# A change to a kernel

A Trainium2 kernel in raw Bass. Each change is traced through the code before it is run; then its result is given, and at the end why.

## The inputs

From the reference program:

~~~python
D_MODEL = 1024
BATCH = 1
SEQ = 512
DEPTH = 2
DEC_BATCH = 8
DEC_SEQ = 8
PAST_LEN = 2048
PAGE_SIZE = 128
N_MIXERS = 2
N_ATTN_LAYERS = (DEPTH + 1) // 2
N_GLA_LAYERS = DEPTH // 2
EPS = 1e-6
WINDOW = 128
HEAD_DIM = 64
N_HEADS = D_MODEL // HEAD_DIM
N_KV_HEADS = 4
GROUP = N_HEADS // N_KV_HEADS
Q_DIM = N_HEADS * HEAD_DIM
KV_DIM = N_KV_HEADS * HEAD_DIM
GLA_HEADS = 4
GLA_DK = D_MODEL // 2
GLA_DV = D_MODEL
GLA_DK_HEAD = GLA_DK // GLA_HEADS
GLA_DV_HEAD = GLA_DV // GLA_HEADS
GLA_GATE_RANK = 16
GLA_GATE_NORMALIZER = 16.0
GLA_CHUNK = 64
GLA_IN_DIM = 2 * GLA_DK + 2 * GLA_DV + GLA_GATE_RANK
D_FF = -(-(8 * D_MODEL) // (3 * 256)) * 256
kernel_name = 'swa_gla_hybrid_decode_step'
_drawn_inputs = setup_inputs
def setup_inputs(seed: int = 0) -> dict:
    key = jax.random.key(seed)
    ks = jax.random.split(key, 18)
    f32 = jnp.float32
    nrm = lambda k, shape, scale: jax.random.normal(k, shape, f32) * scale
    return {
        'x_prompt': nrm(ks[0], (BATCH, SEQ, D_MODEL), 1.0),
        'x_sample': nrm(ks[1], (DEC_BATCH, DEC_SEQ, D_MODEL), 1.0),
        'cache_k': nrm(ks[2], (N_ATTN_LAYERS, DEC_BATCH, WINDOW, N_KV_HEADS, HEAD_DIM), 1.0),
        'cache_v': nrm(ks[3], (N_ATTN_LAYERS, DEC_BATCH, WINDOW, N_KV_HEADS, HEAD_DIM), 1.0),
        'state_gla': nrm(ks[4], (N_GLA_LAYERS, DEC_BATCH, GLA_HEADS, GLA_DK_HEAD, GLA_DV_HEAD), 1.0),
        'norm_mix': 1.0 + nrm(ks[5], (DEPTH, D_MODEL), 0.05),
        'norm_ffn': 1.0 + nrm(ks[6], (DEPTH, D_MODEL), 0.05),
        'norm_final': 1.0 + nrm(ks[7], (D_MODEL,), 0.05),
        'w_attn_in': nrm(ks[8], (N_ATTN_LAYERS, D_MODEL, Q_DIM + 2 * KV_DIM), D_MODEL ** -0.5),
        'w_attn_out': nrm(ks[9], (N_ATTN_LAYERS, Q_DIM, D_MODEL), Q_DIM ** -0.5),
        'attn_sinks': nrm(ks[10], (N_ATTN_LAYERS, N_HEADS), 0.5),
        'w_gla_in': nrm(ks[11], (N_GLA_LAYERS, D_MODEL, GLA_IN_DIM), D_MODEL ** -0.5),
        'w_gla_gate_up': nrm(ks[12], (N_GLA_LAYERS, GLA_GATE_RANK, GLA_DK), GLA_GATE_RANK ** -0.5),
        'b_gla_gate': nrm(ks[13], (N_GLA_LAYERS, GLA_DK), 0.1),
        'gla_out_norm': 1.0 + nrm(ks[14], (N_GLA_LAYERS, GLA_DV_HEAD), 0.05),
        'w_gla_out': nrm(ks[15], (N_GLA_LAYERS, GLA_DV, D_MODEL), GLA_DV ** -0.5),
        'w_ffn_in': nrm(ks[16], (DEPTH, D_MODEL, 2 * D_FF), D_MODEL ** -0.5),
        'w_ffn_out': nrm(ks[17], (DEPTH, D_FF, D_MODEL), D_FF ** -0.5),
    }
def setup_inputs(seed=0):
    import zlib
    import numpy as np
    out = dict(_drawn_inputs(seed))
    spreads = {}
    factors = {}
    for name, (base, spread) in spreads.items():
        noise = np.random.default_rng([zlib.crc32(name.encode()), seed]).standard_normal(out[name].shape)
        drawn = base * np.exp(spread * noise) if base else spread * noise
        out[name] = __import__('jax').numpy.asarray(drawn.astype(out[name].dtype))
    for name, factor in factors.items():
        out[name] = (out[name] * factor).astype(out[name].dtype)
    return out
~~~

## The kernel

This version passes the check below. Parts that the changes do not touch are left out, as marked.

~~~python
from contextlib import ExitStack
import numpy as np
import concourse.bass as bass
from concourse import mybir
F32 = mybir.dt.float32
FR = mybir.dt.float32r
BF16 = mybir.dt.bfloat16
U8 = mybir.dt.uint8
WIDTH = {F32: 4, FR: 4, BF16: 2, U8: 1}
ALU = mybir.AluOpType
ACT = mybir.ActivationFunctionType
P = 128
D = 1024
KC = D // P
NP_TOK = 512
NB, NT = 8, 8
NS_TOK = NB * NT
N = NP_TOK + NS_TOK
H = N // 2
NQB = NP_TOK // P
TT = NQB + 1
WIN = 128
HD = 64
NKV, GRP = 4, 4
CTX = WIN + NT
GH, DK, DV = 4, 128, 256
CH = 64
NCH = NP_TOK // CH
FF = 2816
FC = FF // P
RANK = 16
EPS = 1e-6
NEG = -1.0e30
SLOPES = np.exp2(-8.0 * np.arange(1, NKV * GRP + 1, dtype=np.float32) / np.float32(NKV * GRP)).astype(np.float32)
B_V0, B_K, B_Q, B_O0 = 0, 2, 4, 12
B_F1 = [20, 121]
B_F2 = [64, 165]
# ... lines 38 to 50 stand in the diff
        self.value = {k: i + 1 for i, k in enumerate(keys)}
        self.seen = 0
    def __getitem__(self, key):
        return self.value[key]
    def one(self, *key):
        self.seen += 1
        key = key[0] if len(key) == 1 else key
        assert self.value[key] == self.seen, (key, self.value[key], self.seen)
        return 1
class Chain:
    def __init__(self, eng, sem):
        self.eng, self.sem, self.n = eng, sem, 0
    def link(self, ins):
        self.n += 1
        ins.then_inc(self.sem, 1)
        self.eng.wait_ge(self.sem, self.n)
# ... lines 67 to 85 left out
        for c, at in enumerate(parts):
# ... lines 87 to 90 left out
    for at, unit in zip(parts, units):
# ... lines 92 to 124 left out
def gla_scalar_events():
    out = [(w, 0) for w in ("abs", "exp", "ln", "e1", "e2", "ek", "dec", "e3")]
    for h in range(GH):
        n = h + 1 < GH
        out += ([("hi", h - 1)] if h else []) + ([(w, h + 1) for w in ("abs", "exp", "ln")] if n else [])
# ... lines 130 to 135 stand in the diff
    with ExitStack() as es:
        def sem(name):
            return es.enter_context(nc.semaphore(name))
        arena = es.enter_context(nc.sbuf_tensor("arena", [P, 212800], U8))
        here = [16512]
        def at(name, off, shape, dt=F32):
            return nc.alloc_sbuf_tensor_at(name, shape, dt, offset=off)
# ... lines 143 to 146 left out
        def sb(name, shape, dt=F32):
            return at(name, take(int(np.prod(shape[1:])) * WIDTH[dt]), shape, dt)
        x = sb("x", [P, KC, N])
        xhi = sb("xhi", [P, KC, N], FR)
        xlo = sb("xlo", [P, KC, N], FR)
        wst = sb("wst", [P, STAGE, 1024])
        whi = sb("whi", [P, RING, 1024], FR)
        wlo = sb("wlo", [P, RING, 1024], FR)
        acc = sb("acc", [P, N])
# ... lines 156 to 158 left out
        ident = sb("ident", [P, P])
        mean1 = sb("mean1", [P, P])
        gains = sb("gains", [P, 5, KC])
        rcol = sb("rcol", [P, 8])
        scol = sb("scol", [P, 8])
        epsz = sb("epsz", [P, 2])
        epsc, zero = epsz[:, 0:1], epsz[:, 1:2]
        sinkp = sb("sinkp", [P, 8, 2])
        sinks = sb("sinks", [P, 4])
        nm = sb("nm", [P, 2, 4])
        dn = sb("dn", [P, 2, 4])
        rd = sb("rd", [P, 2, 4])
        bm = sb("bm", [P, 2, NB])
# ... lines 172 to 178 stand in the diff
        hlo_at = take(FC * N * 4)
        hhi = at("hhi", hhi_at, [P, FC, N], FR)
        hlo = at("hlo", hlo_at, [P, FC, N], FR)
        tail = take(12480)
# ... lines 183 to 186 left out
        r1, r2 = hhi_at + KC * N * 4, hlo_at + KC * N * 4
# ... lines 188 to 191 left out
        bias = at("bias", r2, [P, 16, 256])
# ... lines 193 to 200 left out
        QK = at("QK", hlo_at, [P, KC, N])
        VG = at("VG", r1, [P, TT, D])
        q1 = at("q1", r1 + 20480, [P, N])
        k1 = at("k1", r1 + 22784, [P, N])
        q2 = at("q2", r1 + 25088, [P, N])
        k2 = at("k2", r1 + 27392, [P, N])
        ke = at("ke", r1 + 29696, [P, TT, P])
        bb = at("bb", r2, [P, 2, N])
        t1 = at("t1", r2 + 4608, [P, N])
# ... lines 210 to 223 stand in the diff
        junk = acc
        ps = es.enter_context(nc.psum_tensor("ps", [P, 8, 512], F32))
        s_x = [sem(f"x_loaded{c}") for c in range(KC)]
        s_gain = sem("gains_loaded")
# ... lines 228 to 230 left out
        s_glac = sem("gla_tables_loaded")
# ... lines 232 to 238 left out
        w_used = sem("blocks_done")
        x_new, sq_done, hi_done = sem("x_updated"), sem("squares_done"), sem("x_hi_done")
        acc_done, lo_done = sem("squares_added"), sem("x_lo_done")
        norm_mm, std_done, rbc_done = sem("norm_summed"), sem("rms_done"), sem("inv_rms_done")
        tile_read = Tally(sem("tile_read"), tiles_in_order())
        g_read, u_read = [sem("g_read0"), sem("g_read1")], [sem("u_read0"), sem("u_read1")]
        silu_done = [sem("silu_done0"), sem("silu_done1")]
        h_hi, h_lo = [sem("h_hi0"), sem("h_hi1")], [sem("h_lo0"), sem("h_lo1")]
        d_mul = [sem("down_scaled0"), sem("down_scaled1")]
        y_done, s_y = sem("y_done"), sem("y_stored")
        v_chain, a_chain = sem("vector_chain"), sem("scalar_chain")
        s_ktx = sem("new_keys_placed")
        sc_done, sm_done, ex_done, pr_done = sem("scores_done"), sem("scores_biased"), sem("exp_done"), sem("probs_done")
        pt_done, pt_read, pv_done = sem("probs_turned"), sem("probs_turned_copied"), sem("pv_done")
# ... lines 253 to 259 stand in the diff
        ga = Tally(sem("gla_scalar"), gla_scalar_events())
        v_read = Tally(sem("v_tiles_read"), [(part, t) for part in range(3) for t in range(TT)])
        block = es.enter_context(nc.Block())
        def split_of(n):
            return ((w_split, n + 1) if n < EARLY else (early_split, n + 1 - EARLY) if n < O_HALF
                    else (w_split, n + 1 - LATER))
# ... lines 266 to 272 left out
        def _(sp):
            w = io["w_blocks"]
            sp.dma_start(wst[:, 0, :], w[0]).then_inc(arrived[0], 16)
            for n in range(1, STAGE):
                if n == 2:
                    for c in range(2, KC):
                        sp.dma_start(x[:, c, :], io["x"][:, c, :]).then_inc(s_x[c], 16)
# ... lines 280 to 286 stand in the diff
            for b in range(4):
                r = slice(32 * b, 32 * b + 32)
                r0 = 64 * (b % 2)
                sp.dma_start(bm[r, :, :], io["bm"][r0:r0 + 32, b // 2::2, :]).then_inc(s_rows, 16)
                for gg in range(2):
                    h = slice(2 * gg, 2 * gg + 2)
                    sp.dma_start(sbias[r, h, :], io["sbias"][32 * gg:32 * gg + 32]).then_inc(s_rows, 16)
                    sp.dma_start(sinks[r, h], io["sinks"][32 * gg:32 * gg + 32]).then_inc(s_rows, 16)
            for n in range(STAGE, O_HALF + STAGE):
                sp.wait_ge(*split_of(n - STAGE))
# ... lines 297 to 348 left out
        def _(pe):
            mm = nc.tensor.matmul
            def three(out, stat, mov, start, stop):
                mm(out, stat[0], mov[0], start=start, stop=False)
                mm(out, stat[0], mov[1], start=False, stop=False)
                return mm(out, stat[1], mov[0], start=False, stop=stop)
# ... lines 355 to 367 left out
            def tile(n, b, src, before=None):
                pe.wait_ge(*split_of(n))
                if before is not None:
                    pe.wait_ge(tile_read.sem, tile_read[before])
                feature_block(b, n % RING, src, 0, KC, True, True).then_inc(w_used, 1)
            def norm_sums(k, b, columns):
                if k == 0:
                    pe.wait_ge(s_const, 16 * N_CONST)
                pe.wait_ge(acc_done, KC * (k + 1))
                for a in range(2):
                    ins = mm(ps[:, b + a, 0:H], mean1[:, :], acc[:, a * H:(a + 1) * H], start=True, stop=True)
# ... lines 379 to 386 stand in the diff
                for i in range(nblk):
                    n = n0 + i
                    pe.wait_ge(*split_of(n))
                    for c in range(per):
                        k = i * per + c
                        if fresh is not None:
                            pe.wait_ge(lo_done, KC * fresh + k + 1)
                        if k == norm_before:
                            norm_sums(fresh, 0, True)
                        w = slice(c * width, (c + 1) * width)
                        for t in range(TT):
                            m = min(P, N - t * P)
# ... lines 399 to 404 stand in the diff
            tile(B_K, 0, xs)
            pe.wait_ge(v_read.sem, v_read[0, 0])
            tile(B_K + 1, 2, xs)
            tile(B_Q, 0, xs, before=("K", 0))
            pe.wait_ge(v_read.sem, v_read[0, TT - 1])
            pe.wait_ge(tile_read.sem, tile_read["K", 1])
# ... lines 411 to 438 left out
            def turn(d, blk):
# ... lines 440 to 442 left out
                if STEPS[d][0] == "p":
                    for hd in range(2):
                        for kc in range(0 if 2 * STEPS[d][2] + blk else 1, 2):
                            ins = mm(ps[:, bank, (2 * hd + kc) * P:(2 * hd + kc + 1) * P],
                                     SC[:, 2 * blk + hd, kc * P:(kc + 1) * P], ident[:, :], start=True, stop=True,
                                     is_transpose=True)
# ... lines 449 to 542 left out
            def ffn(l):
# ... lines 544 to 556 left out
                def down(m, odd, first):
# ... lines 558 to 561 left out
                    for j, nch in enumerate((8, 8, 6)):
                        n = m * 3 + (B_F2[l] + j)
                        pe.wait_ge(w_split, n + (1 - LATER))
                        if first and not odd and j == 0:
                            pe.wait_ge(h_lo[l], FC - 1)
                        if first and not odd and j == 2:
                            pe.wait_ge(h_lo[l], FC)
                        feature_block(2 * odd, (B_F2[l] + 3 * odd + j) % RING, hs, 8 * j, nch, j == 0,
                                      j == 2).then_inc(w_used, 1)
                for m in range(2):
                    down(m, m, True)
                with pe.Fori(1, KC // 2) as r:
                    for odd in range(2):
# ... lines 575 to 594 stand in the diff
                if h + 1 < GH:
                    pe.wait_ge(gv.sem, gv["z", h + 1])
                else:
                    pe.wait_ge(gv.sem, gv["yt", h - 1])
                for t in range(NQB):
# ... lines 600 to 612 stand in the diff
                pe.wait_ge(gv.sem, gv["ats", h])
                for u, (b, c) in enumerate(((6, 0), (7, 1), (4, 4), (5, 5))):
                    for i in range(2):
                        r = slice(CH * (c % 2), CH * (c % 2) + CH)
                        ins = mm(ps[:, b, i * DV:(i + 1) * DV], ke[r, (c + 2 * i) // 2, :],
                                 VG[r, (c + 2 * i) // 2, h * DV:(h + 1) * DV], start=True, stop=True)
# ... lines 619 to 653 stand in the diff
                    for t in range(NQB):
                        ins = mm(ps[:, 6 + d, t * P:(t + 1) * P], og[:, t, d * P:(d + 1) * P], ident[:, :],
# ... lines 656 to 663 stand in the diff
            last_in = {0: ("q", 0), 2: ("k", 0)}
            blk = B_HEAD + 2
            def project_out(m, c0, c1):
                if c0 == 0:
                    pe.wait_ge(*split_of(B_O1 + m))
                    pe.wait_ge(tile_read.sem, tile_read[last_in[2 * m]])
                pe.wait_ge(gv.sem, gv["lo", (c1 - 1) // 2])
                ins = feature_block(2 * m, (B_O1 + m) % RING, hs, 0, KC, True, True, part=(c0, c1))
                if c1 == KC:
                    ins.then_inc(w_used, 1)
# ... lines 674 to 706 left out
        def _(dve):
            chain = Chain(dve, v_chain)
            tt, ts, stt = nc.vector.tensor_tensor, nc.vector.tensor_scalar, nc.vector.scalar_tensor_tensor
# ... lines 710 to 715 left out
            def prepare(k, m, first=False):
                if k < 4:
                    dve.wait_ge(hi_done, m + (KC * k + 1))
                    stt(chunk(xlo, m), chunk(x, m), gain(k, m), raw(chunk(xhi, m)), ALU.mult,
                        ALU.subtract).then_inc(lo_done, 1)
                dve.wait_ge(sq_done, m + (KC * k + 1))
                if first:
                    if k:
                        dve.wait_ge(norm_mm, k)
                    nc.vector.tensor_copy(acc[:, :], sq[:, :]).then_inc(acc_done, 1)
                else:
                    dve.wait_ge(acc_done, m + KC * k)
                    tt(acc[:, :], acc[:, :], sq[:, :], ALU.add).then_inc(acc_done, 1)
            def inv_rms(k, columns):
# ... lines 730 to 743 stand in the diff
                dve.wait_ge(w_used, n + 1)
                ins = (tt(dst, pair(b), halves(rbc), ALU.mult) if scale is None else
                       stt(dst, pair(b), scale, halves(rbc), ALU.mult, ALU.mult))
                ins.then_inc(tile_read.sem, tile_read.one(*key))
            dve.wait_ge(arrived[0], 16)
            chain.link(nc.vector.tensor_copy(whi[:, 0, :], wst[:, 0, :]))
            tt(wlo[:, 0, :], wst[:, 0, :], raw(whi[:, 0, :]), ALU.subtract).then_inc(w_split, 1)
# ... lines 751 to 829 left out
            def sample_views(t, bank):
                gg, bh = divmod(t, 2)
                src = ps[:, bank, 0:P].rearrange("p (b j k) -> p j b k", b=4, j=GRP)
                tok = slice(NP_TOK + 32 * bh, NP_TOK + 32 * bh + 32)
# ... lines 834 to 880 left out
            def ffn(l):
                k = 2 * l + 1
                inv_rms(k, False)
                def hidden(f, first):
                    dve.wait_ge(w_used, f * 2 + (B_F1[l] + 1))
                    if not first:
                        dve.wait_ge(silu_done[l], f)
                    tt(halves(gs), pair(0), halves(rbc), ALU.mult).then_inc(g_read[l], 1)
                    dve.wait_ge(w_used, f * 2 + (B_F1[l] + 2))
                    dve.wait_ge(silu_done[l], f + 1)
                    tt(halves(h32), pair(2), halves(sg), ALU.mult).then_inc(u_read[l], 1)
                    dve.wait_ge(h_hi[l], f + 1)
                    tt(chunk(hlo, f), h32[:, :], raw(chunk(hhi, f)), ALU.subtract).then_inc(h_lo[l], 1)
# ... lines 894 to 899 stand in the diff
                    dve.wait_ge(d_mul[l], m + 1)
                    tt(chunk(x, m), gs[:, :], chunk(x, m), ALU.add).then_inc(x_new, 1)
                    prepare(k + 1, m, first and not odd)
                for m in range(2):
                    down(m, m, True)
                with dve.Fori(1, KC // 2) as r:
# ... lines 906 to 922 stand in the diff
            def sample_view(t):
                return t[:, NP_TOK:N].rearrange("p (c k) -> p c k", k=NT)
            def sig(ins, key, h):
                ins.then_inc(gv.sem, gv.one(key, h))
            def gates(h):
                dve.wait_ge(gp.sem, gp["z", h])
                if h >= 2:
                    dve.wait_ge(gv.sem, gv["lo", h - 2])
                ts(halves(t1), pair(4), bgate[:, h:h + 1], None, ALU.add).then_inc(gv.sem, gv.one("z", h))
            def decay(h):
                dve.wait_ge(ga.sem, ga["ln", h])
                stt(t1[:, :], t1[:, :], 0.0, t2[:, :], ALU.min, ALU.subtract).then_inc(gv.sem, gv.one("la", h))
# ... lines 935 to 940 stand in the diff
                for view, k in ((prompt_view, CH), (sample_view, NT)):
                    ins = tt(view(t1), view(b), view(b)[:, :, k // 2:k // 2 + 1].to_broadcast([P, 8, k]), ALU.subtract)
                ins.then_inc(gv.sem, gv.one("d1", h))
                for view, k in ((prompt_view, CH), (sample_view, NT)):
                    ins = tt(view(t2), view(b)[:, :, k - 1:k].to_broadcast([P, 8, k]), view(b), ALU.subtract)
                ins.then_inc(gv.sem, gv.one("d2", h))
                dve.wait_ge(tile_read.sem, tile_read["k", h])
# ... lines 948 to 956 stand in the diff
            def read_block(key, n, b):
                kind, i = key
                if kind == "q":
                    read_tile(key, n, b, cols(QK, 2 * i), DK ** -0.5)
                elif kind == "k":
                    read_tile(key, n, b, cols(QK, 2 * i + 1))
                else:
                    if i:
                        dve.wait_ge(silr_done, i)
# ... lines 966 to 972 left out
            def turned_outputs(h):
# ... lines 974 to 981 left out
                dve.wait_ge(ga.sem, ga["hi", h])
                for d, y in enumerate((t1, t2)):
                    ins = tt(hlo[:, 2 * h + d, :], y[:, :], raw(hhi[:, 2 * h + d, :]), ALU.subtract)
                sig(ins, "lo", h)
            def masked_scores(h):
# ... lines 987 to 1006 stand in the diff
                for c in range(NCH):
                    bk = ((6, 7), (4, 5))[c // 4][c % 2]
                    u = ps[:, bk, (c // 2 % 2) * DV:(c // 2 % 2 + 1) * DV]
                    if c % 4 == 0:
                        dve.wait_ge(gp.sem, gp[("u1", "u3")[c // 4], h])
# ... lines 1012 to 1022 left out
            def sequence_states(h):
                dve.wait_ge(gp.sem, gp["v3", h])
                for b in range(NB):
                    ins = stt(S0[:, b, :], S0[:, b, :], dcol[:, h % 2, 8 + b:9 + b],
                              ps[:, (5, 6, 7, 4)[b // 2], (b % 2) * DV:(b % 2 + 1) * DV], ALU.mult, ALU.add)
# ... lines 1028 to 1039 stand in the diff
                ahead = head_blocks(h)
                nxt = h + 1 < GH
                for j in range(4):
                    if j < len(ahead):
# ... lines 1044 to 1073 left out
        def _(act):
            chain = Chain(act, a_chain)
            fn = nc.scalar.activation
# ... lines 1077 to 1080 left out
            def prepare(k, m, first=False):
                if k:
                    act.wait_ge(x_new, m + (KC * (k - 1) + 1))
                if k < 4:
                    fn(chunk(xhi, m), chunk(x, m), ACT.Copy, scale=gain(k, m)).then_inc(hi_done, 1)
                if k or not first:
                    act.wait_ge(acc_done, m + KC * k)
                fn(sq[:, :] if isinstance(m, int) else sq[:, :].unsqueeze(1), chunk(x, m),
                   ACT.Square).then_inc(sq_done, 1)
            def rms(k, b, columns):
                act.wait_ge(norm_mm, k + 1)
                ins = fn(halves(std), pair(b), ACT.Sqrt, bias=epsc[:, :])
# ... lines 1093 to 1100 stand in the diff
                act.wait_ge(w_used, n - (RING - 1))
                fn(whi[:, n % RING, :], wst[:, n % STAGE, :], ACT.Copy).then_inc(early_hi, 1)
            act.dma_start(gains[:, :, :], io["gains"]).then_inc(s_gain, 16)
            for c in range(2):
                act.dma_start(x[:, c, :], io["x"][:, c, :]).then_inc(s_x[c], 16)
# ... lines 1106 to 1125 left out
            def exps(d, blk):
# ... lines 1127 to 1130 left out
                for r in range(2 * blk, 2 * blk + 2):
                    ins = fn(SC[:, r, c0:end + 1], SC[:, r, c0:end + 1], ACT.Exp, scale=-1.0, bias=nm[:, par, r:r + 1],
                             accum_out=dn[:, par, r:r + 1])
# ... lines 1134 to 1147 left out
            def o_high(d):
# ... lines 1149 to 1154 left out
                else:
                    gg, bh = divmod(STEPS[d][1], 2)
                    src = ps[:, bank, 0:P].rearrange("p (b j k) -> p j b k", b=4, j=GRP)
                    tok = slice(NP_TOK + 32 * bh, NP_TOK + 32 * bh + 32)
# ... lines 1159 to 1185 left out
            def ffn(l):
# ... lines 1187 to 1196 left out
                n0 = B_F1[l] + 2
# ... lines 1198 to 1211 left out
                for m in range(KC):
                    for j in range(3 if m < KC - 1 else 1):
                        split(2 * FC + 3 * m + j)
                    prepare(k + 1, m, m == 0)
# ... lines 1216 to 1226 stand in the diff
                act.wait_ge(ga.sem, ga["abs", h])
                fn(t2[:, :], t2[:, :], ACT.Exp, scale=-1.0).then_inc(ga.sem, ga.one("exp", h))
                act.wait_ge(ga.sem, ga["exp", h])
                fn(t2[:, :], t2[:, :], ACT.Ln, bias=1.0).then_inc(ga.sem, ga.one("ln", h))
            def decays(h):
                b, g = bb[:, h % 2, :], 1.0 / 16.0
                if h:
                    act.wait_ge(gp.sem, gp["kes", h - 1])
                act.wait_ge(gv.sem, gv["d1", h])
# ... lines 1236 to 1245 left out
                    act.wait_ge(gv.sem, gv["qm", h - 1])
# ... lines 1247 to 1250 left out
            def output_hi(h):
                act.wait_ge(gv.sem, gv["yt", h])
                for d, y in enumerate((t1, t2)):
                    ins = fn(hhi[:, 2 * h + d, :], y[:, :], ACT.Copy)
                ins.then_inc(ga.sem, ga.one("hi", h))
            def turned_keys(h):
                if h:
                    act.wait_ge(gp.sem, gp["v3", h - 1])
# ... lines 1259 to 1282 stand in the diff
                for j in range(4):
                    if j < len(ahead) and ahead[j][0] == "r":
                        act.wait_ge(tile_read.sem, tile_read[ahead[j]])
                        fn(silr[:, ahead[j][1], :], rz[:, :], ACT.Silu).then_inc(silr_done, 1)
                    if j == 0:
                        if h:
                            act.wait_ge(gv.sem, gv["v", h - 1])
                            act.dma_start(io["s_sample"][h - 1], S0[:, :, :]).then_inc(s_s0out, 16)
# ... lines 1291 to 1301 left out
                        act.wait_ge(gv.sem, gv["sb", h])
# ... lines 1303 to 1316 left out
def tables():
# ... lines 1318 to 1327 left out
    gg, j, tok = rows // 32 % 2, rows // 8 % 4, rows % 8
# ... lines 1329 to 1335 left out
    t["cm"] = np.tile(((s // CH == q // CH) & (s <= q)).astype(f), (1, 4))
# ... lines 1337 to 1380 left out
def kernel(x_prompt, x_sample, cache_k, cache_v, state_gla, norm_mix, norm_ffn, norm_final,
# ... lines 1382 to 1407 left out
    io = {k: nc.dram_tensor(k + "_in", v.shape, mybir.dt.from_np(v.dtype), kind="ExternalInput").ap()
# ... lines 1409 to 1412 left out
    for k, shape in outs.items():
        io[k] = nc.dram_tensor(k + "_out", shape, F32, kind="ExternalOutput").ap()
# ... lines 1415 to 1427 left out
~~~

## The check

Each version is built for the chip and then run in the instruction-level simulator with its race detector on. The run must end, and the outputs must be finite and agree with the reference within bounds. A version can fail by a data race, a semaphore race, a deadlock, NaN or inf, wrong values, a read of memory that it has not written, or a refusal by the build. The simulator fills memory that was never written with NaN and refuses most reads of bytes that still belong to an earlier tile.

## Change 1, to the kernel above

~~~diff
--- before.py
+++ after.py
@@ -38,13 +38,15 @@
 B_VG, B_GATE, B_VG2, B_HEAD, B_O1 = 88, 92, 93, 97, 113
 NBLK = 189
 YS = 320
+SPREAD = NS_TOK // 4
 EARLY, O_HALF = B_Q, B_O0 + 4
+VG_BANK = (3, 4, 5, 6, 7)
 HI_PARTS = [(1, EARLY, True), (O_HALF, B_F2[0] + 24, False),
             (B_F2[0] + 24, B_F1[1] + 2, True), (B_F1[1] + 2, NBLK, False)]
 LATER = O_HALF - EARLY
 STAGE = 4
 RING = 2
-N_CONST, N_ROWS, N_ATTC, N_GLAC = 8, 20, 3, 4
+N_CONST, N_ROWS, N_ATTC, N_GLAC = 7, 20, 3, 10
 class Tally:
     def __init__(self, sem, keys):
         self.sem = sem
@@ -130,6 +132,8 @@
         out += [("ke", h)] + ([(w, h + 1) for w in ("e1", "e2", "ek", "dec")] if n else [])
         out += [(w, h) for w in ("og", "sq", "rt")] + ([("e3", h + 1)] if n else [])
     return out + [("hi", GH - 1)]
+def packed(ap):
+    return ap.rearrange("p (j r i) -> p j r i", j=4, r=2)[:, :, 0, :]
 def raw(ap):
     return ap.bitcast(F32)
 def build(nc, io):
@@ -172,7 +176,7 @@
         bgate = sb("bgate", [P, GH])
         gnorm = sb("gnorm", [P, 2])
         wup = sb("wup", [RANK, GH, P])
-        km1 = sb("km1", [NS_TOK, NB])
+        kmask = sb("kmask", [P, 2])
         ss = sb("ss", [P, 2, 8])
         dcol = sb("dcol", [P, 2, 16])
         hhi_at = take(FC * N * 4)
@@ -210,14 +214,18 @@
         t2 = at("t2", r2 + 6912, [P, N])
         AT = at("AT", r2 + 9216, [P, TT, P])
         S = at("S", r2 + 11776, [P, NCH, DV])
-        qm = at("qm", r2 + 19968, [P, NB, NB, NT])
-        km = at("km", r2 + 22016, [NS_TOK, NB, P])
+        qm = at("qm", r2 + 19968, [P, 4, 2, SPREAD])
+        km = at("km", r2 + 20480, [P, 2, P])
+        gds = at("gds", r2 + 21504, [P, N], FR)
+        wz = at("wz", r2 + 23808, [P, GH, P], FR)
+        k1s = at("k1s", r2 + 31232, [P, P])
+        k2s = at("k2s", r2 + 31744, [P, P])
+        shi = at("shi", tail + 2304, [P, KC, P], FR)
+        slo = at("slo", tail + 6400, [P, KC, P], FR)
         og = at("og", r2 + 26112, [P, TT, DV])
         rz = at("rz", tail, [P, N])
         S0 = at("S0", tail + 2304, [P, NB, DV])
-        cm = at("cm", tail + 10496, [P, 4 * P], U8)
-        cms = at("cms", tail + 11008, [NS_TOK, NS_TOK], U8)
-        eye8 = at("eye8", tail + 11072, [P, NB, NB])
+        cm = at("cm", tail + 10496, [P, TT * P], U8)
         scanm = at("scanm", tail + 11328, [P, N], BF16)
         QS = sq
         gd = sq
@@ -253,7 +261,8 @@
         o_hi, o_lo = sem("attn_o_hi"), sem("attn_o_lo")
         unit_done, unit_read = sem("out_unit_done"), sem("out_unit_read")
         even_done = sem("out_even_tile_done")
-        silr_done = sem("silu_r_done")
+        silr_done, gates_ready = sem("silu_r_done"), sem("gates_ready")
+        sums_spread, samples_spread = sem("sample_squares_spread"), sem("samples_spread")
         s_s0in, s_s0out, s_sp = sem("sample_states_loaded"), sem("sample_states_stored"), sem("prompt_state_stored")
         gp = Tally(sem("gla_tensor"), gla_tensor_events())
         gv = Tally(sem("gla_vector"), gla_vector_events())
@@ -280,7 +289,7 @@
                 sp.dma_start(wst[:, n, :], w[n]).then_inc(arrived[n], 16)
                 if n == 2:
                     consts = (("epsc", epsc), ("mean1", mean1), ("ident", ident), ("sinkp", sinkp),
-                              ("bgate", bgate), ("gnorm", gnorm), ("wup", wup), ("km1", km1))
+                              ("bgate", bgate), ("gnorm", gnorm), ("wup", wup))
                     assert len(consts) == N_CONST
                     for name, t in consts:
                         sp.dma_start(t[tuple(slice(None) for _ in t.shape)], io[name]).then_inc(s_const, 16)
@@ -379,8 +388,11 @@
                 if columns:
                     for t in range(TT):
                         m = min(P, N - t * P)
-                        ins = mm(ps[0:m, 2, 2 * t:2 * t + 2], acc[:, t * P:t * P + m], mean1[:, 0:2],
-                                 start=True, stop=True)
+                        tok = acc[:, t * P:t * P + m]
+                        if k == 2 and t == NQB:
+                            pe.wait_ge(sums_spread, 1)
+                            m, tok = P, k1s[:, :]
+                        ins = mm(ps[0:m, 2, 2 * t:2 * t + 2], tok, mean1[:, 0:2], start=True, stop=True)
                 ins.then_inc(norm_mm, 1)
             def v_blocks(n0, nblk, width, fresh=None, norm_before=None):
                 per = KC // nblk
@@ -399,6 +411,27 @@
                             tok = slice(t * P, t * P + m)
                             ins = three(ps[0:m, 3 + t, 0:width], (xhi[:, k, tok], xlo[:, k, tok]),
                                         (whi[:, n % RING, w], wlo[:, n % RING, w]), k == 0, k == KC - 1)
+                    ins.then_inc(w_used, 1)
+            def vg_blocks(n0, fresh=None, norm_before=None):
+                for n in range(n0, n0 + 4):
+                    pe.wait_ge(*split_of(n))
+                    for c in range(2):
+                        k = 2 * (n - n0) + c
+                        if fresh is not None:
+                            pe.wait_ge(lo_done, KC * fresh + k + 1)
+                        if k == norm_before:
+                            norm_sums(fresh, 0, True)
+                        w = slice(c * 512, (c + 1) * 512)
+                        for t in range(NQB):
+                            tok = slice(t * P, (t + 1) * P)
+                            three(ps[:, VG_BANK[t], :], (xhi[:, k, tok], xlo[:, k, tok]),
+                                  (whi[:, n % RING, w], wlo[:, n % RING, w]), k == 0, k == KC - 1)
+                    pe.wait_ge(samples_spread, 1)
+                    for c in range(2):
+                        k = 2 * (n - n0) + c
+                        w = slice(c * 512, (c + 1) * 512)
+                        ins = three(ps[:, VG_BANK[NQB], :], (shi[:, k, :], slo[:, k, :]),
+                                    (whi[:, n % RING, w], wlo[:, n % RING, w]), k == 0, k == KC - 1)
                     ins.then_inc(w_used, 1)
             v_blocks(B_V0, 2, 256, fresh=0, norm_before=KC - 1)
             pe.wait_ge(std_done, 1)
@@ -575,20 +608,20 @@
                         down(r * 2 + odd, odd, False)
             ffn(0)
             pe.wait_ge(x_new, 16)
-            v_blocks(B_VG, 4, 512, fresh=2, norm_before=6)
+            vg_blocks(B_VG, fresh=2, norm_before=6)
             pe.wait_ge(std_done, 3)
             tile(B_GATE, 0, xs)
             pe.wait_ge(v_read.sem, v_read[1, TT - 1])
-            v_blocks(B_VG2, 4, 512)
+            vg_blocks(B_VG2)
             tile(B_HEAD, 0, xs, before=("gate", 0))
             pe.wait_ge(v_read.sem, v_read[2, TT - 1])
             def gate_pre(h):
                 if h == 0:
-                    pe.wait_ge(s_glac, 16 * N_GLAC)
+                    pe.wait_ge(gates_ready, 1)
                 else:
                     pe.wait_ge(gv.sem, gv["on", h - 2] if h > 1 else gv["z", 0])
                 for a in range(2):
-                    ins = mm(ps[:, 4 + a, 0:H], wup[:, h, :], gd[0:RANK, a * H:(a + 1) * H], start=True, stop=True)
+                    ins = mm(ps[:, 4 + a, 0:H], wz[0:96, h, :], gds[0:96, a * H:(a + 1) * H], start=True, stop=True)
                 ins.then_inc(gp.sem, gp.one("z", h))
             def scores_and_keys(h):
                 pe.wait_ge(gv.sem, gv["k2", h])
@@ -600,13 +633,12 @@
                     ts = slice(t * P, (t + 1) * P)
                     ins = mm(ps[:, 6, ts], k1[:, ts], q1[:, ts], start=True, stop=True)
                 ins.then_inc(gp.sem, gp.one("at", h))
-                mm(ps[0:NS_TOK, 7, 0:NS_TOK], k1[:, NP_TOK:N], q1[:, NP_TOK:N], start=True,
-                   stop=True).then_inc(gp.sem, gp.one("ats", h))
+                mm(packed(ps[:, 7, 0:P]), k1s[:, :], q1[:, NP_TOK:N], start=True, stop=True).then_inc(gp.sem, gp.one("ats", h))
                 for t in range(NQB):
                     ts = slice(t * P, (t + 1) * P)
                     ins = mm(ps[:, 4, ts], k2[:, ts], ident[:, :], start=True, stop=True, is_transpose=True)
                 ins.then_inc(gp.sem, gp.one("ke", h))
-                mm(ps[0:NS_TOK, 5, 0:P], k2[:, NP_TOK:N], ident[:, :], start=True, stop=True,
+                mm(ps[:, 5, 0:P], k2s[:, :], ident[:, :], start=True, stop=True,
                    is_transpose=True).then_inc(gp.sem, gp.one("kes", h))
             def state_updates(h):
                 pe.wait_ge(ga.sem, ga["ke", h])
@@ -619,35 +651,36 @@
                     ins.then_inc(gp.sem, gp.one(f"u{u}", h))
             def outputs(h):
                 pe.wait_ge(gv.sem, gv["sb", h])
-                for o in range(2):
-                    for i in range(2):
-                        t = 2 * o + i
-                        out = slice(i * DV, (i + 1) * DV)
-                        mm(ps[:, 6 + o, out], AT[:, t, :], VG[:, t, h * DV:(h + 1) * DV], start=True,
-                           stop=False, skip_group_check=True)
-                        for c in (2 * t, 2 * t + 1):
-                            if c:
-                                r = slice(CH * (c % 2), CH * (c % 2) + CH)
-                                ins = mm(ps[r, 6 + o, out], q2[:, c * CH:(c + 1) * CH], S[:, c - 1, :],
-                                         start=False, stop=True, skip_group_check=True)
-                    ins.then_inc(gp.sem, gp.one(f"o{o}", h))
+                hv = slice(h * DV, (h + 1) * DV)
+                for t in range(NQB):
+                    mm(ps[:, 6 + t // 2, t % 2 * DV:(t % 2 + 1) * DV], AT[:, t, :], VG[:, t, hv], start=t % 2 == 0,
+                       stop=False, skip_group_check=True)
+                mm(ps[:, 4, 0:DV], AT[:, NQB, :], VG[:, NQB, hv], start=True, stop=False, skip_group_check=True)
+                for t in range(NQB):
+                    for c in (2 * t, 2 * t + 1):
+                        if c:
+                            r = slice(CH * (c % 2), CH * (c % 2) + CH)
+                            ins = mm(ps[r, 6 + t // 2, t % 2 * DV:(t % 2 + 1) * DV], q2[:, c * CH:(c + 1) * CH],
+                                     S[:, c - 1, :], start=False, stop=True, skip_group_check=True)
+                    if t % 2:
+                        ins.then_inc(gp.sem, gp.one(f"o{t // 2}", h))
                 pe.wait_ge(gv.sem, gv["qm", h])
                 pe.wait_ge(s_s0in, 16 * (h + 1))
-                mm(ps[0:NS_TOK, 4, 0:DV], AT[0:NS_TOK, NQB, 0:NS_TOK],
-                   VG[0:NS_TOK, NQB, h * DV:(h + 1) * DV], start=True, stop=False)
-                for b in range(NB):
-                    ins = mm(ps[0:NS_TOK, 4, 0:DV], qm[:, b, :, :], S0[:, b, :], start=False,
-                             stop=(b == NB - 1))
+                for e in range(2):
+                    for j in range(4):
+                        ins = mm(ps[32 * j:32 * j + SPREAD, 4, 0:DV], qm[:, j, e, :], S0[:, 2 * j + e, :], start=False,
+                                 stop=(e == 1), skip_group_check=True)
                 ins.then_inc(gp.sem, gp.one("os", h))
             def sequence_updates(h):
                 pe.wait_ge(gv.sem, gv["km", h])
-                for i, b in enumerate((5, 6, 7, 4)):
-                    if i == 1:
-                        pe.wait_ge(ga.sem, ga["og", h])
-                    for e in range(2):
-                        ins = mm(ps[:, b, e * DV:(e + 1) * DV], km[:, 2 * i + e, :],
-                                 VG[0:NS_TOK, NQB, h * DV:(h + 1) * DV], start=True, stop=True)
-                    ins.then_inc(gp.sem, gp.one(f"v{i}", h))
+                pe.wait_ge(ga.sem, ga["og", h])
+                for e in range(2):
+                    for j, b in enumerate((5, 6, 7, 4)):
+                        r = slice(32 * j, 32 * j + 32)
+                        ins = mm(ps[:, b, e * DV:(e + 1) * DV], km[r, e, :], VG[r, NQB, h * DV:(h + 1) * DV],
+                                 start=True, stop=True)
+                        if e == 1:
+                            ins.then_inc(gp.sem, gp.one(f"v{j}", h))
             def turn_outputs(h):
                 pe.wait_ge(gv.sem, gv["on", h])
                 for d in range(2):
@@ -656,8 +689,8 @@
                                  start=True, stop=True, is_transpose=True)
                     ins.then_inc(gp.sem, gp.one(f"y{d}", h))
                 for d in range(2):
-                    ins = mm(ps[:, 5, YS + d * NS_TOK:YS + (d + 1) * NS_TOK], og[0:NS_TOK, NQB, d * P:(d + 1) * P],
-                             ident[0:NS_TOK, 0:NS_TOK], start=True, stop=True, is_transpose=True)
+                    ins = mm(ps[:, 5, YS + d * NS_TOK:YS + (d + 1) * NS_TOK], og[:, NQB, d * P:(d + 1) * P],
+                             packed(ident[:, :]), start=True, stop=True)
                 ins.then_inc(gp.sem, gp.one("ys", h))
             gate_pre(0)
             tile(B_HEAD + 1, 2, xs)
@@ -730,14 +763,15 @@
                 dve.wait_ge(std_done, k + 1)
                 ins = nc.vector.reciprocal(rbc[:, :], std[:, :])
                 if columns:
+                    m = P if k == 2 else NS_TOK
                     nc.vector.reciprocal(rcol[:, 0:NQB], scol[:, 0:NQB])
-                    ins = nc.vector.reciprocal(rcol[0:NS_TOK, NQB:TT], scol[0:NS_TOK, NQB:TT])
+                    ins = nc.vector.reciprocal(rcol[0:m, NQB:TT], scol[0:m, NQB:TT])
                 ins.then_inc(rbc_done, 1)
                 dve.wait_ge(rbc_done, k + 1)
             def read_values(part, last_block, dst, c0, width):
                 dve.wait_ge(w_used, last_block + 1)
                 for t in range(TT):
-                    m = min(P, N - t * P)
+                    m = P if part else min(P, N - t * P)
                     ts(dst[0:m, t, c0:c0 + width], ps[0:m, 3 + t, 0:width], rcol[0:m, t:t + 1], None,
                        ALU.mult).then_inc(v_read.sem, v_read.one(part, t))
             def read_tile(key, n, b, dst, scale=None):
@@ -894,6 +928,11 @@
                 hidden(0, True)
                 with dve.Fori(1, FC) as f:
                     hidden(f, False)
+                if l == 0:
+                    dve.wait_ge(h_lo[0], FC)
+                    nc.vector.memset(raw(shi[:, :, :]), 0.0)
+                    ins = nc.vector.memset(raw(slo[:, :, :]), 0.0)
+                    chain.link(ins)
                 def down(m, odd, first):
                     dve.wait_ge(w_used, m * 3 + (B_F2[l] + 3))
                     tt(halves(gs), pair(2 * odd), halves(rbc), ALU.mult).then_inc(d_mul[l], 1)
@@ -906,17 +945,46 @@
                     for odd in range(2):
                         down(r * 2 + odd, odd, False)
             ffn(0)
-            chain.link(nc.vector.memset(AT[:, :, :], 0.0))
+            chain.link(nc.vector.memset(k1s[:, :], 0.0))
+            dve.wait_ge(lo_done, KC * 3)
+            dve.wait_ge(acc_done, KC * 3)
+            nc.vector.tensor_copy(packed(k1s[:, :]), acc[:, NP_TOK:N].rearrange("p (j i) -> p j i", j=4)
+                                  ).then_inc(sums_spread, 1)
+            for dst, src in ((shi, xhi), (slo, xlo)):
+                ins = nc.vector.tensor_copy(
+                    dst[:, :, :].rearrange("p k (j r i) -> p k j r i", j=4, r=2)[:, :, :, 0, :],
+                    src[:, :, NP_TOK:N].rearrange("p k (j i) -> p k j i", j=4))
+            ins.then_inc(samples_spread, 1)
+            nc.vector.memset(AT[:, :, :], 0.0)
+            nc.vector.memset(qm[:, :, :, :], 0.0)
+            nc.vector.memset(k2s[:, :], 0.0)
+            nc.vector.memset(kmask[:, :], 0.0)
+            nc.vector.memset(cm[:, NQB * P:TT * P], 0)
+            nc.vector.memset(raw(gds[:, :]), 0.0)
+            chain.link(nc.vector.memset(raw(wz[:, :, :]), 0.0))
+            for r in (0, 32):
+                ins = nc.vector.tensor_copy(wz[r:r + RANK, :, :], wup[:, :, :])
+            chain.link(ins)
+            tt(wz[64:64 + RANK, :, :], wup[:, :, :], raw(wz[0:RANK, :, :]), ALU.subtract)
             inv_rms(2, True)
             read_values(1, B_GATE - 1, VG, 0, 512)
             dve.wait_ge(w_used, B_GATE + 1)
             tt(gd[0:RANK, :].rearrange("p (a n) -> p a n", a=2), ps[0:RANK, 0:2, 0:H],
                rbc[0:RANK, :].rearrange("p (a n) -> p a n", a=2),
                ALU.mult).then_inc(tile_read.sem, tile_read.one("gate", 0))
+            dve.wait_ge(tile_read.sem, tile_read["gate", 0])
+            for r in (0, 64):
+                ins = nc.vector.tensor_copy(gds[r:r + RANK, :], gd[0:RANK, :])
+            chain.link(ins)
+            tt(gds[32:32 + RANK, :], gd[0:RANK, :], raw(gds[0:RANK, :]), ALU.subtract).then_inc(gates_ready, 1)
             read_values(2, B_HEAD - 1, VG, 512, 512)
             dve.wait_ge(s_glac, 16 * N_GLAC)
-            nc.vector.tensor_copy(cm[:, :], q1[:, 0:NQB * P])
-            nc.vector.tensor_copy(cms[:, :], k1[0:NS_TOK, 0:NS_TOK])
+            nc.vector.tensor_copy(cm[:, 0:NQB * P], q1[:, 0:NQB * P])
+            for j in range(4):
+                r = slice(32 * j, 32 * j + SPREAD)
+                nc.vector.tensor_copy(packed(cm[r, NQB * P:TT * P]),
+                                      k1[r, 0:NS_TOK].rearrange("p (j i) -> p j i", j=4))
+                nc.vector.tensor_copy(kmask[r, :], k1[r, NS_TOK:NS_TOK + 2])
             chain.link(nc.vector.tensor_copy(scanm[:, :], q2[:, :]))
             def prompt_view(t):
                 return t[:, 0:NP_TOK].rearrange("p (c k) -> p c k", k=CH)
@@ -935,6 +1003,10 @@
                 dve.wait_ge(gv.sem, gv["la", h])
                 nc.vector.tensor_tensor_scan(bb[:, h % 2, :], scanm[:, :], t1[:, :], 0.0, ALU.mult,
                                              ALU.add).then_inc(gv.sem, gv.one("scan", h))
+            def two_parts(t, ts_, k):
+                tt(t[:, 0:NP_TOK], t[:, 0:NP_TOK], k[:, 0:NP_TOK], ALU.mult)
+                return tt(packed(ts_[:, :]), t[:, NP_TOK:N].rearrange("p (j i) -> p j i", j=4),
+                          k[:, NP_TOK:N].rearrange("p (j i) -> p j i", j=4), ALU.mult)
             def decayed(h):
                 b = bb[:, h % 2, :]
                 dve.wait_ge(gv.sem, gv["scan", h])
@@ -948,9 +1020,9 @@
                 dve.wait_ge(ga.sem, ga["e1", h])
                 tt(q1[:, :], q1[:, :], QK[:, 2 * h, :], ALU.mult).then_inc(gv.sem, gv.one("q1", h))
                 dve.wait_ge(ga.sem, ga["e2", h])
-                tt(k1[:, :], k1[:, :], QK[:, 2 * h + 1, :], ALU.mult).then_inc(gv.sem, gv.one("k1", h))
+                two_parts(k1, k1s, QK[:, 2 * h + 1, :]).then_inc(gv.sem, gv.one("k1", h))
                 dve.wait_ge(ga.sem, ga["ek", h])
-                tt(k2[:, :], k2[:, :], QK[:, 2 * h + 1, :], ALU.mult).then_inc(gv.sem, gv.one("k2", h))
+                two_parts(k2, k2s, QK[:, 2 * h + 1, :]).then_inc(gv.sem, gv.one("k2", h))
             def carried(h):
                 dve.wait_ge(ga.sem, ga["e3", h])
                 tt(q2[:, :], q2[:, :], QK[:, 2 * h, :], ALU.mult).then_inc(gv.sem, gv.one("q2", h))
@@ -987,20 +1059,19 @@
                 if h:
                     dve.wait_ge(gp.sem, gp["os", h - 1])
                 dve.wait_ge(gp.sem, gp["at", h])
-                sig(nc.vector.copy_predicated(AT[:, 0:NQB, :], cm[:, :].rearrange("p (t k) -> p t k", k=P),
+                sig(nc.vector.copy_predicated(AT[:, 0:NQB, :], cm[:, 0:NQB * P].rearrange("p (t k) -> p t k", k=P),
                                               ps[:, 6, :].rearrange("p (t k) -> p t k", k=P)), "at", h)
                 dve.wait_ge(gp.sem, gp["ats", h])
-                sig(nc.vector.copy_predicated(AT[0:NS_TOK, NQB, 0:NS_TOK], cms[:, :],
-                                              ps[0:NS_TOK, 7, 0:NS_TOK]), "ats", h)
+                sig(nc.vector.copy_predicated(packed(AT[:, NQB, :]), packed(cm[:, NQB * P:TT * P]), packed(ps[:, 7, 0:P])), "ats", h)
             def by_sequence(h):
                 dve.wait_ge(gv.sem, gv["q2", h])
-                sig(tt(qm[:, :, :, :], sample_view(q2).unsqueeze(1).to_broadcast([P, NB, NB, NT]),
-                       eye8[:, :, :].unsqueeze(3).to_broadcast([P, NB, NB, NT]), ALU.mult), "qm", h)
+                sig(nc.vector.tensor_copy(qm[:, :, :, :].rearrange("p j e (x k) -> p j (e x) k", k=NT)[:, :, 0::3, :],
+                                          q2[:, NP_TOK:N].rearrange("p (j e k) -> p j e k", j=4, e=2)), "qm", h)
                 if h:
                     dve.wait_ge(gp.sem, gp["v3", h - 1])
                 dve.wait_ge(ga.sem, ga["ke", h])
-                sig(tt(km[:, :, :], ke[0:NS_TOK, NQB, :].unsqueeze(1).to_broadcast([NS_TOK, NB, P]),
-                       km1[:, :].unsqueeze(2).to_broadcast([NS_TOK, NB, P]), ALU.mult), "km", h)
+                sig(tt(km[:, :, :], ke[:, NQB, :].unsqueeze(1).to_broadcast([P, 2, P]),
+                       kmask[:, :].unsqueeze(2).to_broadcast([P, 2, P]), ALU.mult), "km", h)
             def states(h):
                 if h:
                     dve.wait_ge(s_sp, 16 * h)
@@ -1028,12 +1099,10 @@
                 sig(ins, "v", h)
             def normed(h):
                 dve.wait_ge(ga.sem, ga["rt", h])
-                nc.vector.reciprocal(ss[:, 1, 0:NQB], ss[:, 1, 0:NQB])
-                sig(nc.vector.reciprocal(ss[0:NS_TOK, 1, NQB:TT], ss[0:NS_TOK, 1, NQB:TT]), "rs", h)
+                sig(nc.vector.reciprocal(ss[:, 1, 0:TT], ss[:, 1, 0:TT]), "rs", h)
                 dve.wait_ge(gv.sem, gv["rs", h])
                 for t in range(TT):
-                    m = P if t < NQB else NS_TOK
-                    ins = ts(og[0:m, t, :], og[0:m, t, :], ss[0:m, 1, t:t + 1], None, ALU.mult)
+                    ins = ts(og[:, t, :], og[:, t, :], ss[:, 1, t:t + 1], None, ALU.mult)
                 sig(ins, "on", h)
             blk = B_HEAD + 2
             for h in range(GH):
@@ -1093,8 +1162,8 @@
                 if columns:
                     fn(scol[:, 0:NQB], ps[:, 2, 0:2 * NQB].rearrange("p (t e) -> p t e", e=2)[:, :, 0], ACT.Sqrt,
                        bias=epsc[:, :])
-                    ins = fn(scol[0:NS_TOK, NQB:TT], ps[0:NS_TOK, 2, 2 * NQB:2 * NQB + 1], ACT.Sqrt,
-                             bias=epsc[0:NS_TOK, :])
+                    m = P if k == 2 else NS_TOK
+                    ins = fn(scol[0:m, NQB:TT], ps[0:m, 2, 2 * NQB:2 * NQB + 1], ACT.Sqrt, bias=epsc[0:m, :])
                 ins.then_inc(std_done, 1)
             def early(n):
                 act.wait_ge(arrived[n % STAGE], 16 * (n // STAGE + 1))
@@ -1216,11 +1285,13 @@
             act.wait_ge(s_out, 16 * 5)
             ffn(0)
             act.wait_ge(x_new, 2 * KC)
-            for dst, name in ((q1[:, 0:NQB * P], "cm"), (k1[0:NS_TOK, 0:NS_TOK], "cms"), (q2[:, :], "scanm"),
-                              (eye8[:, :, :], "eye8")):
+            for dst, name in ((q1[:, 0:NQB * P], "cm"), (q2[:, :], "scanm")):
                 act.dma_start(dst, io[name]).then_inc(s_glac, 16)
+            for j in range(4):
+                r, q = slice(32 * j, 32 * j + SPREAD), slice(SPREAD * j, SPREAD * j + SPREAD)
+                act.dma_start(k1[r, 0:NS_TOK], io["cms"][q, :]).then_inc(s_glac, 16)
+                act.dma_start(k1[r, NS_TOK:NS_TOK + 2], io["km1"][q, 2 * j:2 * j + 2]).then_inc(s_glac, 16)
             act.dma_start(S0[:, :, :], io["s0"][0]).then_inc(s_s0in, 16)
-            rms(2, 0, True)
             def log_term(h):
                 act.wait_ge(gv.sem, gv["z", h])
                 fn(t2[:, :], t1[:, :], ACT.Abs).then_inc(ga.sem, ga.one("abs", h))
@@ -1259,24 +1330,22 @@
                 act.wait_ge(gp.sem, gp["ke", h])
                 fn(ke[:, 0:NQB, :], ps[:, 4, :].rearrange("p (t k) -> p t k", k=P), ACT.Copy)
                 act.wait_ge(gp.sem, gp["kes", h])
-                fn(ke[0:NS_TOK, NQB, :], ps[0:NS_TOK, 5, 0:P], ACT.Copy).then_inc(ga.sem, ga.one("ke", h))
+                fn(ke[:, NQB, :], ps[:, 5, 0:P], ACT.Copy).then_inc(ga.sem, ga.one("ke", h))
             def outputs(h):
                 for o in range(2):
                     act.wait_ge(gp.sem, gp[f"o{o}", h])
                     fn(og[:, 2 * o:2 * o + 2, :], ps[:, 6 + o, :].rearrange("p (t k) -> p t k", k=DV), ACT.Copy)
                 act.wait_ge(gp.sem, gp["os", h])
-                fn(og[0:NS_TOK, NQB, :], ps[0:NS_TOK, 4, 0:DV], ACT.Copy).then_inc(ga.sem, ga.one("og", h))
+                fn(og[:, NQB, :], ps[:, 4, 0:DV], ACT.Copy).then_inc(ga.sem, ga.one("og", h))
                 act.wait_ge(ga.sem, ga["og", h])
                 for t in range(TT):
-                    m = P if t < NQB else NS_TOK
-                    ins = fn(junk[0:m, 0:DV], og[0:m, t, :], ACT.Square, accum_out=ss[0:m, 0, t:t + 1])
+                    ins = fn(junk[:, 0:DV], og[:, t, :], ACT.Square, accum_out=ss[:, 0, t:t + 1])
                     if t < TT - 1:
                         chain.link(ins)
                 ins.then_inc(ga.sem, ga.one("sq", h))
                 act.wait_ge(ga.sem, ga["sq", h])
-                fn(ss[:, 1, 0:NQB], ss[:, 0, 0:NQB], ACT.Sqrt, scale=1.0 / DV, bias=epsc[:, :])
-                fn(ss[0:NS_TOK, 1, NQB:TT], ss[0:NS_TOK, 0, NQB:TT], ACT.Sqrt, scale=1.0 / DV,
-                   bias=epsc[0:NS_TOK, :]).then_inc(ga.sem, ga.one("rt", h))
+                fn(ss[:, 1, 0:TT], ss[:, 0, 0:TT], ACT.Sqrt, scale=1.0 / DV, bias=epsc[:, :]
+                   ).then_inc(ga.sem, ga.one("rt", h))
             for h in range(GH):
                 ahead = head_blocks(h)
                 nxt = h + 1 < GH
~~~

### Trace

1. Hunks in order.
- Constants: `SPREAD` = 16, `VG_BANK` = (3..7), `N_CONST` 8 to 7, `N_GLAC` 4 to 10; `packed` views 128 columns as 4 groups of 16 live out of 32.
- Buffers: `kmask` replaces `km1`; `qm`, `km` shrink; new `gds`, `wz`, `k1s`, `k2s`, `shi`, `slo`; `cms`, `eye8` go; `cm` grows.
- Semaphores: `gates_ready`, `sums_spread`, `samples_spread` are added.
- SP: the `km1` load is dropped.
- PE: norm column sums for k==2 read `k1s`; `vg_blocks` replaces `v_blocks` for VG; the gate matmul uses `wz`/`gds`; sample scores, keys, outputs, updates and turns use spread rows.
- DVE: reciprocals and value reads cover 128 rows; `shi`/`slo` are cleared in `ffn(0)`; spreads, clears and gate splits are added; masks and head helpers change.
- ACT: `scol` uses 128 rows for k==2; the table loads change; the line `rms(2, 0, True)` goes; head copies cover 128 rows.

2. Load counts. The SP tuple now has 7 entries, which equals `N_CONST`. ACT issues cm and scanm (2), then two DMAs for each of four j (8): 10 equals `N_GLAC`. These agree.

3. New addresses. hlo holds 22·576·4 = 50688 bytes and r2 starts 18432 in, so r2 has 32256. `k2s` spans r2+31744 to 32256, exactly the end. `qm` takes 19968..20480, `km` 20480..21504, `gds` 21504..23808, `wz` 23808..25856, `og` 26112..31232 and `k1s` 31232..31744. These are disjoint. `cm` is 640 bytes at tail+10496, ending 11136, before scanm at 11328.

`shi` spans tail+2304..6400 and `slo` tail+6400..10496, 8·128·4 = 4096 bytes each. `S0` spans tail+2304..10496, 8·256·4 = 8192 bytes. So `shi` and `slo` occupy exactly the bytes of `S0`. What separates their lives?

4. Lives of `shi`/`slo`. DVE clears them in `ffn(0)`, chained, before its first `down`. The clear precedes every `x_new` of that `ffn`. After `ffn(0)` DVE waits `lo_done` 24 and `acc_done` 24, and copies into `shi` and `slo`, with `samples_spread` on the last copy. PE reads them at the end of each of the four blocks of `vg_blocks(B_VG)`, then again in `vg_blocks(B_VG2)`, so they must live until `w_used` reaches B_HEAD.

5. Life of `S0`. ACT runs `ffn(0)`, then `act.wait_ge(x_new, 2 * KC)`, then ten table DMAs, then `act.dma_start(S0[:, :, :], io["s0"][0])`. Is there a wait on `samples_spread`, `w_used` or `v_read` between? None is printed; the hunk shows those lines contiguously. ACT's last `prepare(2, 7)` waits only for `acc_done` 23 before its square.

`x_new` 16 comes from DVE's `tt(chunk(x, m)...)` in down(7), before the DVE half of `prepare(2, 7)` and so before the spread copies. The memsets are ordered before the load, but the copies are not, and neither are the PE reads. Could those accesses wait for the load instead? The printed waits on `s_s0in` are in `outputs`, much later. The DMA write of 1 MiB is unordered against DVE's writes and PE's reads of the same bytes.

6. Timing of that pair. The Trainium skill's DMA page gives about 2 µs fixed cost plus transfer time, so 1 MiB is in flight for several microseconds. After ACT's last square, DVE does one add of 576 columns, a clear, a small copy and the spread copies. These fall near or inside the flight. On no schedule does a semaphore order them, whichever side lands first. This is a data race.

7. Removed `rms(2, 0, True)`. Its printed body waits `norm_mm`, writes `std` and `scol`, and increments `std_done`. `rms` still tests `k == 2`, but no call for 2 is printed any more. PE has `pe.wait_ge(std_done, 3)` after `vg_blocks(B_VG)`, and DVE's `inv_rms(2, True)` waits `std_done, k + 1` = 3. The two earlier normalisations supply 1 and 2. ACT proceeds to `log_term`, which needs `gv["z", h]` from DVE, which is stuck. That is a hang too, but it is reached after PE has read `shi` and DVE has copied into it.

8. Gate path. `gds` and `wz` are cleared, then rows 0, 32, 64 filled with chain links before each dependent subtract. K = 96 reads cleared rows as zero. The products are hi·hi, lo·hi and hi·lo. DVE's last subtract carries `gates_ready`. Sound.

9. Sample rows. `k1s` pad rows are zero, so `scol` there is sqrt(eps), finite. The padded `shi` columns give zero rows in bank 7, and `read_values` with m = 128 writes zeros to `VG`. `AT` is cleared; `packed` writes only live columns.

10. Output and update matmuls. In `outputs` the bank 4 group starts with a 128-row matmul, which on the PSUM page clears and sets bits in all four quadrants. The additions into rows 32j..32j+16 then accumulate. `sequence_updates` puts each row tile j in its own bank (5, 6, 7, 4), which respects the page's row-tile rule. `ga["og", h]` now precedes all of them. No operand fault is found here.

11. Weighing. Two faults are certain: the `S0` load over live `shi`/`slo`, and the missing third `std_done`. The racing accesses execute before either engine reaches the wait for `std_done` 3, since the copies precede `inv_rms(2, True)` and the first PE reads precede PE's wait. The race detector should meet the `S0` overlap first. If races were reported only at the end of a run, the hang would show instead. The forecast is a data race, with deadlock as the runner-up.

Verdict before the run: it fails with a data race (chance of passing: 2 in 100).

### Result

The version failed with a data race.

~~~text
RaceCondition: Single-core race (core 0)
WRITE(S0_115) without proper synchronization with prior op READ(shi_111) which is PE instruction #4563, but this WRITE is only synchronized with PE instructions through #4537. The current op is SDMA packets on HWDGE queue of Activation (qActDynamicHW) engines 0,1,2,3,4,5,6,7,8,9,10,11,12,13,14,15 (#21 on engine 0).
Prior Instruction I-2782 :  PE Matmult out=[dt.float32@ps_set+3584:[[4096, 128], [1, 512]]] in=[dt.float32r@wlo_54_set:[[2048, 128], [1, 512]], dt.float32r@shi_111_set:[[1024, 128], [1, 128]]] start_tensor_calc=False stop_tensor_calc=False tile_size=(128, 128) tile_position=(0, 0) 
Current Instruction I-7207 : ACT DMACopy out=[dt.float32@S0_115_set:[[2048, 128], [1, 2048]]] in=[dt.float32@s0_in_set:[[2048, 128], [1, 2048]]] queue=qActDynamicHW mode=Copy oob_is_err=True cce_op=AluOpType.bypass single_packet=False ant_dge_precooked=True  update:S[sample_states_loaded]+=16
~~~

## Trying a fix

Step 5 found this: S0_115, ACT's load, overwrites shi_111 while PE instruction #4563 is unordered against it, only PE through #4537 being covered. Waiting for `w_used` at `B_HEAD` covers both `vg_blocks` passes. Step 7's missing `rms(2, 0, True)` must return ahead of that wait.

~~~diff
--- before.py
+++ after.py
@@ -1292,4 +1292,6 @@
                 act.dma_start(k1[r, 0:NS_TOK], io["cms"][q, :]).then_inc(s_glac, 16)
                 act.dma_start(k1[r, NS_TOK:NS_TOK + 2], io["km1"][q, 2 * j:2 * j + 2]).then_inc(s_glac, 16)
+            rms(2, 0, True)
+            act.wait_ge(w_used, B_HEAD)
             act.dma_start(S0[:, :, :], io["s0"][0]).then_inc(s_s0in, 16)
             def log_term(h):
~~~

`w_used` reaches 97 only after block 96, the last reader of `shi` and `slo`; PE's wait for `samples_spread` carries DVE's copies along. `rms` ahead of the wait supplies `std_done` 3, which PE needs to get there, so no cycle is printed. ACT's next need, `gv["z", 0]`, comes later than block 96 anyway. The risk is a second fault in the head code, which the simulator had not reached, or a left-out split of blocks 88 to 96 on ACT, which is unlikely. Chance of passing: 82 in 100.

The patched version passed the check.

The run confirms that the wait before the `S0` load and the restored `rms(2, 0, True)` together pass the check; neither line was tested alone, and the patched version was not run on a chip. The patch cures the fault. It gives up the overlap of that load with the two `vg_blocks` passes. The forecast's word "unlikely" on a split of blocks 88 to 96 on ACT guessed at left-out lines.

## Why change 1 failed

The deciding rule is the code's address overlap plus a missing order: a load may overwrite bytes only after their last reader, and `x_new` 16 comes before the copies that fill them. The DMA page says that DMA engines do not wait on semaphores, so the wait has to stand on the issuing engine. The load also stood in the passing kernel; no `shi` or `slo` existed there.

On a chip matmuls could read state bytes as activations (not run).

The trace in hindsight. The forecast was right. Step 3 decided it with the equal byte ranges, and step 5 with the absent wait. Step 1 is loose in two places: "norm column sums for k==2 read `k1s`" holds only for t = `NQB`; tiles 0 to 3 still read `acc`. Its "reciprocals and value reads cover 128 rows" holds for `rcol` only where `k == 2`, and for the value reads of tile `NQB` only in parts 1 and 2. Step 5's "only" leaves out the `x_new` 16 wait in the same `prepare`, which does not change its conclusion. Step 9 says "pad rows" of `k1s`, but they are columns: `packed` fills columns of `k1s`, and as the stationary operand its zero columns give the zero rows in bank 2.

Step 11 left open whether race or hang would be reported first; the result settles that for the race. The hang of step 7 was not run. The patched version does not have it, since `rms(2, 0, True)` is back. Step 6's timing is an estimate that the verdict did not need.

To carry over. When a change places new buffers on the bytes of a later-loaded one, check that the load's issuing engine waits for an event ordered after the last reader of the new buffers, not merely for one that precedes their filling. When a call is removed, check which waits counted on its increment.
